# A change to a kernel

A Trainium2 kernel in raw Bass. Each change is traced through the code before it is run; then its result is given, and at the end why.

## The inputs

From the reference program:

~~~python
D_MODEL = 1024
BATCH = 1
SEQ = 1024
DEPTH = 1
GLA_HEADS = 4
GLA_DK = 64
GLA_DV = 128
GLA_QK_WIDTH = GLA_HEADS * GLA_DK
GLA_WIDTH = GLA_HEADS * GLA_DV
GATE_RANK = 16
GATE_NORMALIZER = 16.0
CHUNK = 64
CONV_WIDTH = D_MODEL // 2
CONV_GROUPS = 8
CONV_K = 3
MIX_WIDTH = GLA_WIDTH + CONV_WIDTH
D_FF = int(math.ceil(8 * D_MODEL / 3 / 256) * 256)
NORM_EPS = 1e-6
COL_Q = GLA_QK_WIDTH
COL_K = GLA_QK_WIDTH
COL_V = GLA_WIDTH
COL_G = GLA_WIDTH
COL_A = GATE_RANK
COL_CB = CONV_WIDTH
COL_CC = CONV_WIDTH
COL_CH = CONV_WIDTH
IN_COLS = COL_Q + COL_K + COL_V + COL_G + COL_A + COL_CB + COL_CC + COL_CH
CHUNK_2 = 128
A_WIDTH = D_MODEL
A_GROUPS = 8
A_GROUP_DIM = A_WIDTH // A_GROUPS
N_HEADS = 16
HEAD_DIM = 64
B_WIDTH = N_HEADS * HEAD_DIM
DILATED_PATTERNS = ((128, 1), (512, 4), (2048, 16))
BLOCK = 128
N_BRANCHES = 2
EPS = 1e-6
NEG_INF = -1e30
IN_COLS_2 = 3 * A_WIDTH + 4 * B_WIDTH + N_BRANCHES * D_MODEL
_drawn_inputs = setup_inputs
def setup_inputs(seed=0):
    out = dict(first_inputs(seed))
    for name, value in second_inputs(seed + 1).items():
        if name != "x":
            out[name + "_2"] = value
    return out
def setup_inputs(seed=0):
    import zlib
    import numpy as np
    out = dict(_drawn_inputs(seed))
    spreads = {}
    factors = {'b_gate': 8.0,
     'gla_norm_g': 6.447,
     'norm2_g': 4.673,
     'norm_f_g': 2.711,
     'b_s_2': 8.289,
     'g_v_2': 24.472}
    for name, (base, spread) in spreads.items():
        noise = np.random.default_rng([zlib.crc32(name.encode()), seed]).standard_normal(out[name].shape)
        drawn = base * np.exp(spread * noise) if base else spread * noise
        out[name] = __import__('jax').numpy.asarray(drawn.astype(out[name].dtype))
    for name, factor in factors.items():
        out[name] = (out[name] * factor).astype(out[name].dtype)
    return out
~~~

## The kernel

This version passes the check below. Parts that the changes do not touch are left out, as marked.

~~~python
import concourse.bass as bass
from concourse import mybir
from contextlib import ExitStack
import numpy as np
P = 128
D = 1024
S = 1024
KT = D // P
HALF = 512
EPS = 1e-6
GLA_HEADS, DK, DV, CHUNK, RANK = 4, 64, 128, 64, 16
NCH = S // CHUNK
NBLK = S // P
# ... lines 14 to 80 left out
class Pair:
# ... lines 82 to 89 left out
    def index(self, per=1, k=0):
        return self.count(per, k)
# ... lines 92 to 116 left out
def steps(text, before=True, done=True, head=True, first=True):
# ... lines 118 to 126 left out
AT_O = (13, 15, 18, 20)
# ... lines 128 to 133 left out
def two_blocks(nc, xT, weights, vecs, gate_up, mix_w, mix_b, dist, logm, ident, out):
# ... lines 135 to 138 left out
    with ctx:
        at = {}
        top = (nc.sbuf_base + 63) // 64 * 64
        def place(name, cols, dt=f32, offset=None, rows=P):
            nonlocal top
            shape = [rows] + (list(cols) if isinstance(cols, (list, tuple)) else [cols])
            size = 4 * int(np.prod(shape[1:]))
            if offset is None:
                offset, top = top, top + (size + 63) // 64 * 64
            at[name] = offset
            return nc.alloc_sbuf_tensor_at(name, shape, dt, offset=offset)
        XH = place("x_hi", [KT, S], f32r)
        XL = place("x_lo", [KT, S], f32r)
        WK = place("work", [20, S])
        XR = place("residual", [KT, S])
        wk, xr = at["work"], at["residual"]
# ... lines 155 to 158 left out
        IDN = place("identity", P)
        ONES = place("ones", P)
        R = place("rstd", S)
        RT = place("rstd_tokens", [4, NBLK])
# ... lines 163 to 169 stand in the diff
        ML = place("m_lo", [8, S], f32r, wk + 8 * 4 * S)
        VS = [place(f"gla_v_states{h}", [NCH, DV], f32, (xr, wk + U_V * 4096)[h // 2] + h % 2 * 8192)
              for h in range(GLA_HEADS)]
        KS = place("gla_k_s", [2, S], f32, xr + 4 * 4096)
# ... lines 174 to 180 stand in the diff
        VT = place("att_v", S, f32, xr + 8192)
        QS = place("att_q_split", S, f32r, xr + 12288)
        KH = place("att_k_hi", S, f32r, xr + 16384)
        KL = place("att_k_lo", S, f32r, xr + 20480)
        VHL = place("att_v_split", [2, NBLK, P], f32r, xr + 24576)
        DIST = place("distances", S, f32, wk)
        LOGM = place("log_counts", S, f32, wk + 4096)
        PB0 = place("att_p_early", [4, HALF], f32, wk + 2 * 4096)
# ... lines 189 to 201 left out
        WS = place("w_sums", [4, 4, P], f32, wk + 14 * 4096)
        GATE = WK[:, 16]
        UB = place("p1_p6", HALF, f32, wk + 19 * 4096)
        XSUM = place("x_sum", [4, HALF], f32, wk + 18 * 4096)
        B7, B5, B1, B6 = 2, 3, 0, 1
        ONE, TWO = WK[:, 16], WK[:, 17]
        VTOK, AVSUM = WK[:, 18], WK[:, 18]
        MIXES = place("mix_slices", [2, 2, P], f32, wk + 19 * 4096 + 2048)
# ... lines 210 to 215 stand in the diff
        def psum(name, shape):
            return ctx.enter_context(nc.psum_tensor(name, shape, f32))
        PD = psum("dense", [P, 2, S])
        PA = psum("aux", [P, 4, HALF])
# ... lines 220 to 227 left out
        def sem(name):
            return ctx.enter_context(nc.semaphore(name))
        x_in = [sem(f"x_in{k}") for k in range(KT)]
        vec_in, tab_in, gat_in = sem("vec_in"), sem("tab_in"), [sem("gat_in0"), sem("gat_in1")]
# ... lines 232 to 235 left out
        sq, acc, ss, rr, rt = sem("sq"), sem("acc"), sem("ss"), sem("rr"), sem("rt")
        dg, spr, rs = sem("diagonal"), sem("spread"), sem("rstd_there")
        a_there, last_half = sem("a_there"), sem("last_half")
# ... lines 239 to 241 left out
        s_t, m_t, mh, m_ready = sem("silu_done"), sem("m_t"), sem("mh"), sem("m_ready")
        z_mm, z_abs, z_add, ga, gd = sem("z_mm"), sem("z_abs"), sem("z_add"), sem("gla_act"), sem("gla_dve")
# ... lines 244 to 250 stand in the diff
        w_sel = sem("w_sel")
        sp_x, sp_mx, sp_t = sem("sp_x"), [sem(f"sp_mx{n}") for n in range(KT // 2)], [sem("sp_t0"), sem("sp_t1")]
# ... lines 253 to 276 left out
        SQ_NORM2, SQ_F, SQ_V, SQ_END = 8, 16, 32, 40
# ... lines 278 to 311 left out
        def bank(b):
# ... lines 313 to 327 left out
        def _(sp):
# ... lines 329 to 333 left out
            def loads(c, n):
                if n >= 2:
                    with sp.Fori(0, n // 2) as i:
                        load(Unit(c, i, 2))
                        load(Unit(c + 1, i, 2))
                if n % 2:
                    load(Unit(c + n - 1))
            for k in range(KT):
# ... lines 342 to 351 stand in the diff
                    loads(24, 2)
                if k >= 6:
                    sp.wait_ge(x_ready, 8 + k - 6 + 1)
                sp.dma_start(XR[:, k], xT[k]).then_inc(x_in[k], 16)
            loads(26, U_DUO - 26)
# ... lines 357 to 439 left out
            sp.dma_start(DIST[:], dist).then_inc(tab_in, 16)
            sp.dma_start(LOGM[:], logm).then_inc(tab_in, 16)
# ... lines 442 to 503 left out
            for t in range(2):
                tok = slice(t * HALF, (t + 1) * HALF)
                for k in range(KT):
                    if t and k in STORED_BY_ACT:
                        continue
                    if k in ENDED_BY_ACT:
                        sp.wait_ge(fin_act, len(ENDED_BY_ACT) * t + ENDED_BY_ACT.index(k) + 1)
                    else:
                        sp.wait_ge(fin, ENDED_BY_DVE.index(k) + len(ENDED_BY_DVE) * t + 1)
                    sp.dma_start(out[k][:, tok], XR[:, k, tok]).then_inc(outs, 16)
            sp.wait_ge(outs, 16 * 2 * KT)
        @block.gpsimd
        def _(pool):
# ... lines 517 to 529 left out
            pool.memset(ONES[:], 1.0).then_inc(consts, 1)
            for u in range(2, U_OUT + 2):
                split(Unit(u))
                if u == 3:
                    pool.wait_ge(rs, 1)
                    pool.memset(RESET, 1.0).then_inc(g_const, 1)
                    pool.wait_ge(g_const, 1)
                    pool.memset(RESET.rearrange("p (c t) -> p c t", t=CHUNK)[:, :, 0:1], 0.0).then_inc(g_const, 1)
# ... lines 538 to 548 left out
            def lo_half(p, i):
# ... lines 550 to 552 left out
                pool.tensor_tensor(WL[:, h // 2, at4], quarter(p, i), WH[:, h // 2, at4].bitcast(f32),
                                   ALU.subtract).then_inc(*((d_lo, 1) if i < 6 else (w_lo, 2)))
# ... lines 555 to 592 left out
        def _(pe):
            def unit(u, H=XH, L=XL, nk=KT, ready=None, between=None, half=None, banks=None):
# ... lines 595 to 601 left out
                for g, (t, k) in enumerate(order):
# ... lines 603 to 608 left out
                    tok = slice(t * HALF, (t + 1) * HALF)
                    hi, lo = (H[k][:, tok], L[k][:, tok]) if isinstance(H, list) else (H[:, k, tok], L[:, k, tok])
# ... lines 611 to 626 left out
            def token_sums(count, src, bank=0, blocks=range(NBLK)):
                pe.wait_ge(acc, count)
                for b in blocks:
# ... lines 630 to 640 stand in the diff
            pe.wait_ge(consts, 1)
            for _ in range(WARM):
                pe.matmul(PA[:, 3, 0:P], ONES[:], ONES[:], start=True, stop=True)
            def rank_part(k):
# ... lines 645 to 647 left out
                for t in range(2):
                    tok = slice(t * HALF, (t + 1) * HALF)
# ... lines 650 to 654 left out
            def q_part(k):
# ... lines 656 to 658 left out
                for t in range(2):
                    tok = slice(t * HALF, (t + 1) * HALF)
                    dst = PD[:, 1, tok]
                    pe.matmul(dst, WH[:, 1, k], XH[:, k, tok], start=(k == 0), stop=False)
                    pe.matmul(dst, WH[:, 1, k], XL[:, k, tok], start=False, stop=False)
                    last = pe.matmul(dst, WL[:, 1, k], XH[:, k, tok], start=False, stop=(k == KT - 1))
                if k == KT - 1:
                    last.then_inc(mm_done, 1)
            for k in range(KT + LAG):
                if k < KT:
                    rank_part(k)
# ... lines 670 to 681 stand in the diff
                    src = KS[:, n // 2]
                    pe.wait_ge(gd, 11 + 2 * (n // 2))
# ... lines 684 to 705 left out
            def scores(j):
# ... lines 707 to 709 left out
                else:
                    pe.wait_ge(sc_cp, 2)
                    pe.wait_ge(o_rd, 2)
                for b in range(NBLK):
                    tok = slice(b * P, (b + 1) * P)
                    for p in range(2):
                        rows = slice(p * DK, (p + 1) * DK)
# ... lines 717 to 719 left out
            def outputs(h):
                pe.wait_ge(q_put, h + 1)
                pe.wait_ge(sc_cp, 2 * (h // 2) + 2)
                if h:
                    pe.wait_ge(o_rd, h)
                for c in range(NCH):
                    last = pe.matmul(PA[:, 2 + c // 8, c % 8 * CHUNK:(c % 8 + 1) * CHUNK], VS[h][:, c],
                                     SC[:, h % 2, c // 2, c % 2 * CHUNK:(c % 2 + 1) * CHUNK],
# ... lines 728 to 739 stand in the diff
                    gate_logits()
                for n in AT_TURN.get(u, ()):
                    turn(n)
                if u in AT_KV:
                    chunk_products(AT_KV.index(u))
                if u in AT_NORM:
                    norm_sums(AT_NORM.index(u))
                if u in AT_SCORES:
                    scores(AT_SCORES.index(u))
                if u in AT_O:
                    outputs(AT_O.index(u))
            unit(Unit(U_OUT), H=MIX_H, L=MIX_L, ready=(x_ready, 8))
# ... lines 752 to 758 stand in the diff
                pe.wait_ge(*product(p, i, d_hi, w_hi))
                pe.wait_ge(*product(p, i, d_lo, w_lo))
                h = half(p, i)
                for j in range(4):
                    wh, wl = WH[:, h // 2, 4 * (h % 2) + j], WL[:, h // 2, 4 * (h % 2) + j]
                    pe.matmul(bank(b), wh, hi[:, j], start=(first and j == 0), stop=False, skip_group_check=True)
                    pe.matmul(bank(b), wh, lo[:, j], start=False, stop=False, skip_group_check=True)
                    last = pe.matmul(bank(b), wl, hi[:, j], start=False, stop=(j == 3), skip_group_check=True)
# ... lines 767 to 811 left out
            for n, tiles in enumerate(DOWN_TILES):
                of = [kept(8 * n + k) for k in range(tiles)]
                his, los = [h for h, _ in of], [x for _, x in of]
                unit(Unit(U_DOWN + 8 * n), H=his, L=los, nk=tiles, ready=(m_ready, 8 * n),
                     banks=None if n else ([(joined, 4 * DUOS)], [(evac, U_DOWN)]))
                for m in range(1, 8):
# ... lines 818 to 824 stand in the diff
                pe.wait_ge(avn, g + 1)
                if g:
                    pe.wait_ge(v_tc, 2 * g)
                for b in range(NBLK):
                    last = pe.transpose(PA[:, b // 4, b % 4 * P:(b % 4 + 1) * P],
                                        XR[:, g, b * P:(b + 1) * P], IDN[:])
                    if b % 4 == 3:
                        last.then_inc(v_tp, 1)
            def mixing(g):
# ... lines 834 to 837 left out
                for b in range(NBLK):
                    last = pe.matmul(PA[:, 2 + b // 4, b % 4 * P:(b % 4 + 1) * P],
                                     VTOK[:, b * P:(b + 1) * P], MIXES[:, g % 2, 0],
                                     start=True, stop=True)
                last.then_inc(mix_mm, 1)
# ... lines 843 to 849 stand in the diff
            def v_transposes(pair, q):
                if q == 0:
                    pe.wait_ge(v_in, pair.count(16, 16))
                for b in range(4):
                    last = pe.transpose(PA[:, q, b * P:(b + 1) * P],
                                        VT[:, (4 * q + b) * P:(4 * q + b + 1) * P], IDN[:])
                last.then_inc(vt_tp, 1)
            def score_chunk(pair, m, n):
                i, c, w = chunks_of(m)[n]
                base, sb = steps_before(m), m % 2
                bank = 0 if sb and n % 2 else 2
# ... lines 861 to 873 left out
            def turn_p(pair, m, k):
                base, sb = steps_before(m), m % 2
                bank = k % 2 if sb else 1
# ... lines 877 to 886 left out
            def weigh_v(pair, m, k):
# ... lines 888 to 891 left out
                lo = max(0, k - 4 * sb) * P
# ... lines 893 to 922 left out
            def last_sums(t, of):
                pe.wait_ge(*((acc, SQ_END + KT - 1) if of == 0 else (sq, SQ_END + KT + t)))
# ... lines 925 to 929 left out
            def last_spread(t):
                pe.wait_ge(dg, 6 + t)
# ... lines 932 to 944 left out
        def _(act):
            def split(u):
# ... lines 947 to 951 left out
                act.copy(WH[:, u.slot], WR[:, u.slot]).then_inc(w_hi, 1)
# ... lines 953 to 959 left out
            def square(src, n, scale=1.0):
                if n >= 2:
                    act.wait_ge(acc, n - 1)
                act.activation(WK[:, TMP + n % 2], src, ACT.Square, scale=scale).then_inc(sq, 1)
            def root(n, cols=slice(0, NBLK)):
                act.wait_ge(rr, n)
                act.activation(RT[:, n % 4, cols], RT[:, n % 4, cols], ACT.Sqrt).then_inc(rt, 1)
            def rstd(n, dst=R[:], bank=0):
                act.wait_ge(spr, n)
                act.copy(dst, one(PA[:, bank:bank + 2])).then_inc(rs, 1)
# ... lines 970 to 972 left out
            for k in range(KT):
                act.wait_ge(x_in[k], 16)
                act.activation(XH[:, k], XR[:, k], ACT.Copy, scale=vec(V_G1 + k)).then_inc(xh, 1)
                if k == 0:
                    act.wait_ge(w_raw[0], 16)
                    act.copy(WH[:, 0, :, 0:RANK], WR[:, 0, :, 0:RANK]).then_inc(w_hi, 1)
                if k == 1:
                    act.wait_ge(w_raw[1], 16)
                    act.copy(WH[:, 1], WR[:, 1]).then_inc(w_hi, 1)
# ... lines 982 to 984 left out
            root(1)
            for u in range(1, U_OUT):
# ... lines 987 to 992 stand in the diff
                        act.activation(ZE[j], one(PA[:, 2 * j:2 * j + 2]), ACT.Abs, bias=vec(V_BG + j)
                                       ).then_inc(z_abs, 1)
# ... lines 995 to 1010 left out
                for n in AT_TURN.get(u, ()):
# ... lines 1012 to 1015 left out
                    if i < 2:
                        act.copy(KTOK[:, blocks, i * P:(i + 1) * P], src).then_inc(g_tc, 1)
                    else:
                        of = VS[i - 2][:].rearrange("p (b e) d -> p e b d", e=2)
                        act.copy(of[rows_v(0), 0, blocks], src[rows_v(0)])
                        act.copy(of[rows_v(1), 1, blocks], src[rows_v(1)]).then_inc(g_tc, 1)
# ... lines 1022 to 1025 left out
                if u in AT_SCORES:
                    for h in (2 * AT_SCORES.index(u), 2 * AT_SCORES.index(u) + 1):
# ... lines 1028 to 1031 left out
                        for e in range(2):
                            last = act.copy(SC[rows_s(e), h % 2, :, rows_v(e)], q[:, e])
                        last.then_inc(q_put, 1)
                if u in AT_O:
                    h = AT_O.index(u)
                    act.wait_ge(o_mm, h + 1)
                    act.copy(MIXED[h], one(PA[:, 2:4])).then_inc(o_cp, 1)
# ... lines 1039 to 1045 stand in the diff
                    act.activation(GT, GT, ACT.Sqrt).then_inc(o_rs, 1)
                for k in AT_SPLIT.get(u, ()):
# ... lines 1048 to 1051 left out
                    act.copy(MIX_H[k], MIXED[k]).then_inc(xh, 1)
            def hi_part(k, src, scale=None):
                if scale is None:
                    act.copy(XH[:, k], src).then_inc(xh, 1)
# ... lines 1056 to 1073 left out
            def hi_sum(n, src, sums=0):
                act.wait_ge(t_sum, sums + n + 1)
                act.copy(TX[:, n, 0], src).then_inc(t_hi, 1)
            def hi_again(e, t, p=0):
                act.wait_ge(mm_done, units_before(p))
                act.wait_ge(t_sum, 4 if p < DUOS else 8)
                tok = slice(t * HALF, (t + 1) * HALF)
                act.copy(XHV[:, e, :, tok], XV[:, e, :, tok]).then_inc(b_hi, 1)
            def hi_half(p, i):
# ... lines 1083 to 1086 left out
                if i in (0, 1, 3, 6):
                    act.wait_ge(w_sum, 4 * p + (0, 1, 3, 6).index(i) + 1)
# ... lines 1089 to 1093 left out
            def keep_p1(p):
                act.wait_ge(prod, 6 * p + 3)
                act.wait_ge(evac, units_before(p))
                act.copy(UB[:], bank(B1)).then_inc(p1_kept, 1)
            def silu_left(p):
                act.wait_ge(prod, 6 * p + 5)
                act.wait_ge(m_t, T_DUO + p)
                act.activation(GATE[:, 0:HALF], bank(B1), ACT.Silu).then_inc(p12, 1)
# ... lines 1102 to 1104 left out
            def m_hi(t):
# ... lines 1106 to 1117 left out
                act.copy(kept(t)[0], WK[:, 12 + t % 2]).then_inc(mh, 1)
# ... lines 1119 to 1165 left out
            act.copy(WH[:, u.slot], WR[:, u.slot]).then_inc(w_hi, 1)
# ... lines 1167 to 1325 left out
            def p_hi(pair, m, k):
                base, sb = steps_before(m), m % 2
                lo = max(0, k - 4 * sb) * P
                bank = k % 2 if sb else 1
# ... lines 1330 to 1333 left out
            def o_part(pair, m):
                act.wait_ge(pv, pair.count(24, steps_before(m) + 4 + 4 * (m % 2)))
                act.copy(OT[0:DH], PA[DH:P, 3]).then_inc(o_half, 1)
# ... lines 1337 to 1343 left out
            def store(pair, m):
                if m == 0:
                    act.wait_ge(ya_up, pair.count(1, 1))
                    act.dma_start(d_ya[pair.index()], MXL[:]).then_inc(sp_ya, 16)
                elif m >= 2:
                    act.wait_ge(g_act, pair.count(4, m + 1))
                    act.dma_start((d_ga, d_gb)[m - 2][pair.index()], GAB[:, m - 2]).then_inc(sp_t[m - 2], 16)
            def store_y(pair):
                act.wait_ge(yb_up, pair.count(1, 1))
                act.dma_start(d_yb[pair.index()], Y[:]).then_inc(sp_x, 16)
# ... lines 1354 to 1407 left out
            for k in range(KT):
# ... lines 1409 to 1416 left out
                act.activation(MH[:, k], WK[:, TMP + n % 2], ACT.Copy, scale=0.5).then_inc(mh, 1)
# ... lines 1418 to 1421 left out
            for k in range(KT):
# ... lines 1423 to 1426 left out
                if k < KT - 1:
                    act.wait_ge(evac, U_WO + k + 1)
                    act.activation(WK[:, 2 + n % 2], XR[:, k], ACT.Square).then_inc(sq, 1)
            act.preload_act_table(ACT.Sqrt)
            for t in range(2):
                tok = slice(t * HALF, (t + 1) * HALF)
                act.wait_ge(evac, U_WO + KT + t)
                act.activation(WK[:, 2 + n % 2, tok], XR[:, KT - 1, tok], ACT.Square).then_inc(sq, 1)
# ... lines 1435 to 1438 left out
                act.copy(R[:, tok], PA[:, 2]).then_inc(rs, 1)
            gains(1)
            for k in STORED_BY_ACT:
                if k in ENDED_BY_ACT:
                    act.wait_ge(fin_act, len(ENDED_BY_ACT) + ENDED_BY_ACT.index(k) + 1)
                else:
                    act.wait_ge(fin, len(ENDED_BY_DVE) + ENDED_BY_DVE.index(k) + 1)
                act.dma_start(out[k][:, HALF:S], XR[:, k, HALF:S]).then_inc(outs, 16)
        @block.vector
        def _(dve):
            def lo_part(k, src, n, scale=None, H=XH, L=XL, made=xh, ready=x_ready):
                dve.wait_ge(made, n)
                if scale is None:
                    dve.tensor_tensor(L[:, k], src, H[:, k].bitcast(f32), ALU.subtract).then_inc(ready, 1)
                else:
                    dve.scalar_tensor_tensor(L[:, k], src, scale, H[:, k].bitcast(f32),
                                             ALU.mult, ALU.subtract).then_inc(ready, 1)
# ... lines 1456 to 1463 left out
            def mean_recip(n, width=D, bank=0, cols=slice(0, NBLK)):
                dst = RT[:, n % 4, cols]
# ... lines 1466 to 1471 stand in the diff
                dve.tensor_tensor(dst[:, b0 * P:b1 * P].rearrange("p (b t) -> p b t", t=P),
                                  IDN[:].unsqueeze(1).to_broadcast([P, b1 - b0, P]),
                                  RT[:, n % 4, b0:b1].unsqueeze(2).to_broadcast([P, b1 - b0, P]),
                                  ALU.mult).then_inc(dg, 1)
            nonlocal_cv = [0]
            def chain(ins):
                nonlocal_cv[0] += 1
                ins.then_inc(cv, 1)
                dve.wait_ge(cv, nonlocal_cv[0])
# ... lines 1481 to 1485 left out
            dve.tensor_tensor(WH[:, 0, :, RANK:2 * RANK], WR[:, 0, :, 0:RANK], WH[:, 0, :, 0:RANK].bitcast(f32),
                              ALU.subtract).then_inc(w_lo, 1)
            for k in range(KT):
                lo_part(k, XR[:, k], k + 1, vec(V_G1 + k))
                if k == 1:
                    dve.wait_ge(w_hi, 2)
                    dve.tensor_tensor(WL[:, 1], WR[:, 1], WH[:, 1].bitcast(f32), ALU.subtract).then_inc(w_lo, 1)
            for k in range(KT):
                add_square(k, k == 0, WK[:, TMP + 2])
            def raw(u):
                dve.wait_ge(mm_done, u + 1)
                dve.tensor_copy(WK[:, u], PD[:, u]).then_inc(evac, 1)
            dve.wait_ge(mm_done, 1)
# ... lines 1499 to 1510 stand in the diff
                    E, Z, B = ZE[j], ZZ[j], ZB[j]
                    b3 = B.rearrange("p (c t) -> p c t", t=CHUNK)
                    e3 = E.rearrange("p (c t) -> p c t", t=CHUNK)
                    if stage == 1:
# ... lines 1515 to 1521 left out
                        dve.tensor_tensor(e3, b3[:, :, CHUNK - 1:CHUNK].to_broadcast([P, NCH, CHUNK]), b3,
                                          ALU.subtract).then_inc(gd, 1)
# ... lines 1524 to 1528 left out
            def gla_decays():
# ... lines 1530 to 1533 left out
                for j in range(2):
                    dve.wait_ge(ga, 3 + j)
                    dve.wait_ge(z_add, j + 1)
                    dve.scalar_tensor_tensor(ZZ[j], ZZ[j], 0.0, ZE[j], ALU.min, ALU.subtract).then_inc(gd, 1)
                dve.wait_ge(g_const, 2)
                for j in range(2):
                    dve.wait_ge(gd, 1 + j)
                    dve.tensor_tensor_scan(ZB[j], RESET, ZZ[j], 0.0, ALU.mult, ALU.add).then_inc(gd, 1)
# ... lines 1542 to 1554 left out
            def gla_scores(h):
# ... lines 1556 to 1560 left out
                for half in range(2):
                    rows = slice(half * CHUNK, (half + 1) * CHUNK)
                    last = dve.tensor_copy(SC[rows, h % 2, :, rows], ps[rows, :, rows])
                last.then_inc(sc_cp, 1)
            def gla_norm(h):
# ... lines 1566 to 1568 left out
                dve.tensor_scalar(GT, one(PA[:, 2:4]), 1.0 / DV, EPS, ALU.mult, ALU.add).then_inc(o_rd, 1)
            def gla_gate(h):
                O = MIXED[h]
                dve.wait_ge(o_rd, h + 1)
                dve.reciprocal(GT, GT).then_inc(o_rr, 1)
# ... lines 1574 to 1576 left out
                dve.scalar_tensor_tensor(O, O, vec(V_GN), GT, ALU.mult, ALU.mult).then_inc(g_out, 1)
            for u in range(U_OUT):
# ... lines 1579 to 1608 left out
                if u in AT_KV:
                    gla_states(AT_KV.index(u))
# ... lines 1611 to 1616 stand in the diff
                    gla_gate(AT_NORM.index(u - 1))
                for k in AT_SPLIT.get(u, ()):
                    dve.wait_ge(xh, 8 + k + 1)
                    dve.tensor_tensor(MIX_L[k], MIXED[k], MIX_H[k].bitcast(f32), ALU.subtract
# ... lines 1621 to 1624 left out
            for k in range(KT):
                dve.wait_ge(x_in[k], 32)
                add_to_residual(Unit(U_OUT + k), k)
# ... lines 1628 to 1634 stand in the diff
            def gated_tile(t):
                dve.wait_ge(evac, U_GU + 2 * t + 2)
                dve.wait_ge(s_t, t + 1)
                dve.tensor_tensor(m_buffer(t), GATE, m_buffer(t), ALU.mult).then_inc(m_t, 1)
            def lo_sum(n, src, sums=0):
                dve.wait_ge(t_hi, sums + n + 1)
                dve.tensor_tensor(TX[:, n, 1], src, TX[:, n, 0].bitcast(f32), ALU.subtract).then_inc(t_lo, 1)
            def lo_again(n, e, t):
                dve.wait_ge(b_hi, n + 1)
                tok = slice(t * HALF, (t + 1) * HALF)
                dve.tensor_tensor(XLV[:, e, :, tok], XV[:, e, :, tok], XHV[:, e, :, tok].bitcast(f32),
                                  ALU.subtract).then_inc(b_lo, 1)
            def weight_sums(p):
# ... lines 1648 to 1652 left out
                dve.tensor_tensor(WS[:, 0], a11, a21, ALU.subtract).then_inc(w_sum, 1)
                dve.tensor_tensor(WS[:, 1], a21, a22, ALU.add).then_inc(w_sum, 1)
                dve.wait_ge(w_sum, 4 * p + 2)
                dve.tensor_tensor(WS[:, 2], WS[:, 1], a11, ALU.subtract).then_inc(w_sum, 1)
# ... lines 1657 to 1659 left out
                dve.tensor_tensor(WS[:, 3], a12, WS[:, 2], ALU.subtract).then_inc(w_sum, 1)
            def m_lo(t):
                dve.wait_ge(mh, t + 1)
                hi, lo = kept(t)
                dve.tensor_tensor(lo, WK[:, 12 + t % 2], hi.bitcast(f32), ALU.subtract).then_inc(m_ready, 1)
# ... lines 1665 to 1674 left out
            dve.tensor_tensor(XSUM[:], b22, b12, ALU.subtract).then_inc(t_sum, 1)
            dve.wait_ge(t_sum, 1)
            dve.tensor_tensor(b12, b12, b11, ALU.subtract).then_inc(t_sum, 1)
# ... lines 1678 to 1681 left out
            dve.tensor_tensor(XSUM[:], b22, b12, ALU.subtract).then_inc(t_sum, 1)
# ... lines 1683 to 1688 left out
            dve.tensor_tensor(b12, b21, XSUM[:], ALU.subtract).then_inc(t_sum, 1)
# ... lines 1690 to 1700 left out
            for p in range(DUOS):
# ... lines 1702 to 1708 left out
                dve.tensor_tensor(UB[:], UB[:], bank(B6), ALU.add).then_inc(joined, 1)
# ... lines 1710 to 1712 left out
                dve.tensor_tensor(up[:, right], UB[:], bank(B7), ALU.add).then_inc(joined, 1)
                dve.wait_ge(joined, 4 * p + 2)
                dve.tensor_tensor(up[:, right], up[:, right], bank(B5), ALU.add).then_inc(joined, 1)
# ... lines 1716 to 1721 left out
                dve.tensor_tensor(up[:, left], UB[:], bank(B7), ALU.add).then_inc(joined, 1)
                dve.wait_ge(mm_done, U_DUO + 2 * p + 2)
                dve.tensor_tensor(GATE[:, right], UB[:], bank(B5), ALU.add).then_inc(evac, 2)
# ... lines 1725 to 1733 left out
            for n in range(3):
                for k in range(KT):
# ... lines 1736 to 1740 left out
                    if n == 2:
                        lo_part(k, XR[:, k], 24 + k + 1, GG[:, k:k + 1])
                        for t in range(2):
# ... lines 1744 to 1746 left out
                            if k == 0:
                                dve.tensor_copy(dst, WK[:, TMP + t]).then_inc(acc, 1)
                            else:
                                dve.wait_ge(acc, m - 1)
                                dve.tensor_tensor(dst, dst, WK[:, TMP + t], ALU.add).then_inc(acc, 1)
            mean_recip(3)
            V, U = RT[:, 0], RT[:, 3]
            dve.wait_ge(ss, 4)
            dve.wait_ge(rr, 3)
            chain(dve.scalar_tensor_tensor(V, PA[:, 2, 0:NBLK], 1.0 / D, U, ALU.mult, ALU.mult))
            chain(dve.tensor_scalar(V, V, EPS, None, ALU.add))
# ... lines 1758 to 1765 stand in the diff
                                         LOGM[:], ALU.mult, ALU.add).then_inc(bias, 1)
            def head_q(pair, h):
                dve.wait_ge(q_hi, pair.count(2, h + 1))
                dve.scalar_tensor_tensor(QS[DH:P], Q2[DH:P], DH ** -0.5, QS[DH:P].bitcast(f32),
                                         ALU.mult, ALU.subtract).then_inc(q_lo, 1)
            def head_k(pair, h):
                dve.wait_ge(k_hi, pair.count(2, h + 1))
                dve.tensor_tensor(KL[:], K2[:], KH[:].bitcast(f32), ALU.subtract).then_inc(k_lo, 1)
# ... lines 1774 to 1777 left out
            def gated_pair(q):
                k = au_tile(q)
                for n, (t, of) in enumerate(((k + 1, TWO), (k, ONE))):
# ... lines 1781 to 1784 left out
                    dve.tensor_tensor(XR[:, t], XR[:, t], of, ALU.mult).then_inc(mx_upd, 1)
# ... lines 1786 to 1792 left out
            dve.tensor_tensor(XSUM[:], b22, b12, ALU.subtract).then_inc(t_sum, 1)
            dve.wait_ge(t_sum, 5)
            dve.wait_ge(sp_right, 16)
            dve.tensor_tensor(b12, b12, b11, ALU.subtract).then_inc(t_sum, 1)
# ... lines 1797 to 1800 left out
            dve.tensor_tensor(XSUM[:], b22, b12, ALU.subtract).then_inc(t_sum, 1)
# ... lines 1802 to 1805 left out
            dve.tensor_tensor(b12, b21, XSUM[:], ALU.subtract).then_inc(t_sum, 1)
# ... lines 1807 to 1814 left out
            for q in range(V_DUOS):
                p, g = DUOS + q, group(q)
                if is_av(q - 1):
                    for k in (av_tile(q - 1), av_tile(q - 1) + 1):
                        add_square(SQ_V + k, k == 0, AVSUM)
                if is_au(q - 1):
                    gated_pair(q - 1)
                if g is not None:
                    if g == 0:
                        dve.wait_ge(rs, 5)
                    dve.scalar_tensor_tensor(XR[:, g], XR[:, g], vec(V_GV + g), R[:], ALU.mult, ALU.mult
# ... lines 1826 to 1832 stand in the diff
                dve.wait_ge(sp_t[1], puts(q))
                dve.wait_ge(joined, 4 * p + 1)
                dve.tensor_tensor(TWO[:, right], UB[:], bank(B7), ALU.add).then_inc(joined, 1)
                dve.wait_ge(joined, 4 * p + 2)
                dve.tensor_tensor(TWO[:, right], TWO[:, right], bank(B5), ALU.add).then_inc(joined, 1)
# ... lines 1838 to 1844 stand in the diff
                    head_k(Pair(0), 0)
                dve.wait_ge(prod, 6 * p + 6)
                dve.tensor_tensor(TWO[:, left], UB[:], bank(B7), ALU.add).then_inc(joined, 1)
                if g is not None:
                    dve.wait_ge(mix_mm, g + 1)
                    dve.tensor_tensor(XR[:, g].rearrange("p (b t) -> p b t", t=P),
                                      PA[:, 2:4].rearrange("p a (b t) -> p (a b) t", t=P),
                                      MIXES[:, g % 2, 1].unsqueeze(1).to_broadcast([P, NBLK, P]),
                                      ALU.add).then_inc(mixed, 1)
                if q == V_DUOS - 1:
                    dve.wait_ge(b_hi, 9)
                    dve.tensor_tensor(XLV[:, 0, :, right], RIGHT_IN[:], XHV[:, 0, :, right].bitcast(f32),
                                      ALU.subtract).then_inc(b_lo, 1)
                dve.wait_ge(mm_done, units_before(p) + 2)
                dve.wait_ge(sp_t[0], puts(q))
                dve.tensor_tensor(ONE[:, right], UB[:], bank(B5), ALU.add).then_inc(evac, 2)
# ... lines 1861 to 1864 left out
            def biased(pair, m, n):
# ... lines 1866 to 1868 left out
                bank = 0 if sb and n % 2 else 2
# ... lines 1870 to 1889 left out
            def p_lo(pair, m, k):
                base, sb = steps_before(m), m % 2
                lo = max(0, k - 4 * sb) * P
                bank = k % 2 if sb else 1
                dve.wait_ge(ph, pair.count(24, base + k + 1))
                dve.tensor_tensor(PL[:, k % 2, lo:HALF], PA[:, bank, lo:HALF],
                                  PH[:, k % 2, lo:HALF].bitcast(f32), ALU.subtract).then_inc(pl, 1)
# ... lines 1897 to 1909 left out
            def stage(pair, m, before=None, done=None, head=True):
                if m == 1 and not done:
                    dve.wait_ge(sp_mx[3], 32)
                for kind, n in steps(DVE_STEPS[m % 2], bool(before), bool(done), head, m < 2):
# ... lines 1914 to 1934 left out
                    elif kind == "v" and m == 1:
                        dve.wait_ge(v_hi, pair.count(2, n + 1))
                        blk = VHL[:, :, 4 * n:4 * n + 4].rearrange("p h b d -> p b h d")
                        dve.tensor_tensor(blk[:, :, :, DH:P],
                                          PA[:, n].rearrange("p (b h d) -> p b h d", h=2, d=DH),
                                          blk[:, :, :, 0:DH].bitcast(f32), ALU.subtract).then_inc(v_lo, 1)
# ... lines 1941 to 1985 left out
            def ended(t, tiles):
                tok = slice(t * HALF, (t + 1) * HALF)
# ... lines 1988 to 1990 left out
            for t in range(2):
                tok = slice(t * HALF, (t + 1) * HALF)
# ... lines 1993 to 2013 left out
def kernel(**inputs):
# ... lines 2015 to 2028 left out
    parts = [columns(a), columns(q), columns(k), columns(v), columns(g), conv, columns(f["w_out"][0])]
# ... lines 2030 to 2067 left out
~~~

## The check

Each version is built for the chip and then run in the instruction-level simulator with its race detector on. The run must end, and the outputs must be finite and agree with the reference within bounds. A version can fail by a data race, a semaphore race, a deadlock, NaN or inf, wrong values, a read of memory that it has not written, or a refusal by the build. The simulator fills memory that was never written with NaN and refuses most reads of bytes that still belong to an earlier tile. The race detector takes semaphore waits and drains, with what follows from them, as order. Queue order serves between TensorE's matmuls and transposes, except in the row-tile case below; on another engine it does not order a compute instruction's write after an earlier compute instruction's read, whatever the distance. It also counts as data races, when nothing orders them, two engines on one PSUM bank and 32-partition quadrant, reads included; two matmuls from different row tiles of one tiling mode into one bank and quadrant; and two Pool instructions in which different Q7 cores both read or both write the same 16 partitions, the cores being counted from each operand's start partition. A wait on an engine's compute instruction covers its earlier compute instructions. Most reads of SBUF or PSUM bytes last written under another tensor's name are refused, padding included.

## Change 1, to the kernel above

~~~diff
--- before.py
+++ after.py
@@ -163,7 +163,10 @@
         GG = place("gain_product", KT)
         DEC = place("chunk_decay", [GLA_HEADS, NCH])
         STAT = place("softmax_stats", [4, 4])
-        WGU = place("gate_up_w", 2 * P, rows=2 * RANK)
+        WGU = place("gate_up_split", 2 * P, f32r, rows=6 * RANK)
+        RTH = place("rstd_tokens_hi", NBLK, f32r)
+        RTL = place("rstd_tokens_lo", NBLK)
+        RR = place("rstd_split", S, f32r, at["rstd"])
         TMP = 16
         WARM, LAG = 18, 2
         MH = place("m_hi", [8, S], f32r, wk)
@@ -174,7 +177,7 @@
         SC = place("gla_scores", [2, NBLK, P], f32, xr + 4 * 4096)
         KTOK = place("gla_k_tokens", [NBLK, GLA_HEADS * DK], f32, xr + 6 * 4096)
         ZE, ZZ, ZB = ([WK[:, c + j] for j in range(2)] for c in (13, 15, 17))
-        RESET, GSQ, GT = WK[:, 19], WK[:, 18], WK[:, 19]
+        RESET, GT = WK[:, 19], WK[:, 19]
         MIXED = [XR[:, 6], XR[:, 7], WK[:, U_V], WK[:, U_V + 1], WK[:, 13], WK[:, 14], WK[:, 15], WK[:, 19]]
         Q2 = place("att_q", S, f32, xr)
         K2 = place("att_k", S, f32, xr + 4096)
@@ -210,6 +213,9 @@
         RIGHT_IN = place("x_even_right", [4, HALF], f32, wk + 4 * 4096)
         R1 = WK[:, 19]
         WKR = place("work_split", [20, S], f32r, wk)
+        RAW_UP = place("gate_up_w", 2 * P, f32, wk + 14 * 4096, rows=6 * RANK)
+        A_SPLIT = place("a_split", S, f32r, wk + 13 * 4096, rows=6 * RANK)
+        GSQ_RAW, GSQ_HI, GSQ_LO = WK[:, 0], WKR[:, 18], WKR[:, 0]
         MIX_H = [WKR[:, t] for t in (9, 10, 11, 12, 2, 3, 4, 7)]
         MIX_L = [WKR[:, t] for t in (0, 1, U_V, U_V + 1, 13, 14, 15, 19)]
         PBS = [PB0, PB1]
@@ -244,7 +250,8 @@
         g_tp, g_tc, kv_mm, st_c = sem("g_tp"), sem("g_tc"), sem("kv_mm"), sem("state_c")
         g_const, sc_mm, sc_cp, sc_sel, o_mm = sem("g_const"), sem("sc_mm"), sem("sc_cp"), sem("sc_sel"), sem("o_mm")
         o_cp, o_sq, o_ss, o_rr, o_rs = sem("o_cp"), sem("o_sq"), sem("o_ss"), sem("o_rr"), sem("o_rs")
-        o_rd = sem("o_rd")
+        o_rd, o_lo = sem("o_rd"), sem("o_lo")
+        a_hi, a_lo, g_up = sem("a_hi"), sem("a_lo"), sem("gate_up_split")
         g_silu, g_out, q_put = sem("g_silu"), sem("g_out"), sem("q_put")
         av_t, av_g, avn, v_tp, v_tc, mix_mm, mixed = (sem(n) for n in
             ("av_t", "av_g", "avn", "v_tp", "v_tc", "mix_mm", "mixed"))
@@ -342,10 +349,11 @@
                 sp.dma_start(XR[:, k], xT[k]).then_inc(x_in[k], 16)
                 if k < 2:
                     load(Unit(k))
-            for r in range(2):
-                sp.dma_start(WGU[r * RANK:(r + 1) * RANK], gate_up).then_inc(tab_in, 16)
+            loads(2, 2)
             sp.dma_start(IDN[:], ident).then_inc(tab_in, 16)
-            loads(2, 22)
+            for r in range(6):
+                sp.dma_start(RAW_UP[r * RANK:(r + 1) * RANK], gate_up).then_inc(tab_in, 16)
+            loads(4, 20)
             sp.wait_ge(o_mm, GLA_HEADS)
             for k in range(KT):
                 if k == 6:
@@ -630,11 +638,12 @@
                     last = pe.matmul(PA[:, bank, b:b + 1], src[:, b * P:(b + 1) * P], ONES[:, 0:1],
                                      start=True, stop=True)
                 last.then_inc(ss, 1)
-            def spread(n, diagonals, bank=0, halves=range(2)):
+            def spread(n, hi, lo, bank=0):
                 pe.wait_ge(dg, n)
-                for t in halves:
-                    last = pe.matmul(PA[:, bank + t], ONES[:], diagonals[:, t * HALF:(t + 1) * HALF],
-                                     start=True, stop=True)
+                for t in range(2):
+                    tok = slice(t * HALF, (t + 1) * HALF)
+                    pe.matmul(PA[:, bank + t], ONES[:].bitcast(f32r), hi[:, tok], start=True, stop=False)
+                    last = pe.matmul(PA[:, bank + t], ONES[:].bitcast(f32r), lo[:, tok], start=False, stop=True)
                 last.then_inc(spr, 1)
             def beside(**steps):
                 return lambda g: [f() for f in steps.get(f"g{g}", ())]
@@ -670,12 +679,13 @@
                 if k >= LAG:
                     q_part(k - LAG)
             def gate_logits():
-                pe.wait_ge(tab_in, 48)
-                pe.wait_ge(a_there, 1)
+                pe.wait_ge(g_up, 2)
+                pe.wait_ge(a_hi, 2)
+                pe.wait_ge(a_lo, 1)
                 for j in range(2):
                     for t in range(2):
                         last = pe.matmul(PA[:, 2 * j + t], WGU[:, j * P:(j + 1) * P],
-                                         WK[0:2 * RANK, 0, t * HALF:(t + 1) * HALF], start=True, stop=True)
+                                         A_SPLIT[:, t * HALF:(t + 1) * HALF], start=True, stop=True)
                     last.then_inc(z_mm, 1)
             def turn(n):
                 if n < 4:
@@ -728,12 +738,13 @@
                                      start=True, stop=True)
                 last.then_inc(o_mm, 1)
             def norm_sums(h):
-                pe.wait_ge(o_sq, h + 1)
+                pe.wait_ge(o_lo, h + 1)
                 for t in range(2):
-                    last = pe.matmul(PA[:, 2 + t], ONES[:], GSQ[:, t * HALF:(t + 1) * HALF],
-                                     start=True, stop=True)
+                    tok = slice(t * HALF, (t + 1) * HALF)
+                    pe.matmul(PA[:, 2 + t], ONES[:].bitcast(f32r), GSQ_HI[:, tok], start=True, stop=False)
+                    last = pe.matmul(PA[:, 2 + t], ONES[:].bitcast(f32r), GSQ_LO[:, tok], start=False, stop=True)
                 last.then_inc(o_ss, 1)
-            norm1 = {2: beside(g6=[lambda: token_sums(8, WK[:, TMP + 2])], g13=[lambda: spread(1, WK[:, TMP + 3])])}
+            norm1 = {2: beside(g6=[lambda: token_sums(8, WK[:, TMP + 2])], g13=[lambda: spread(1, WKR[:, TMP + 3], WKR[:, TMP + 2])])}
             for u in range(2, U_OUT):
                 unit(Unit(u), between=norm1.get(u))
                 if u == AT_Z:
@@ -752,7 +763,7 @@
             units(U_OUT + 1, 7, H=MIX_H, L=MIX_L)
             unit(Unit(U_GU), ready=(x_ready, 16),
                  between=beside(g8=[lambda: token_sums(16, WK[:, TMP + 2])],
-                                g12=[lambda: spread(2, WK[:, TMP + 3])]))
+                                g12=[lambda: spread(2, WKR[:, TMP + 3], WKR[:, TMP + 2])]))
             for u in range(U_GU + 1, U_DUO):
                 unit(Unit(u))
             def times(p, i, hi, lo, b, first):
@@ -818,7 +829,7 @@
                     unit(Unit(U_DOWN + 8 * n + m), H=his, L=los, nk=tiles)
             unit(Unit(U_W), ready=(x_ready, 24), between=beside(
                 g8=[lambda: token_sums(31, WK[:, TMP + 2]), lambda: token_sums(32, WK[:, TMP + 3], 2)],
-                g15=[lambda: spread(3, WK[:, 8]), lambda: spread(4, WK[:, TMP + 3], 2)]))
+                g15=[lambda: spread(3, WKR[:, 8], WKR[:, 10]), lambda: spread(4, WKR[:, TMP + 3], WKR[:, 11], 2)]))
             for d in range(1, V_DIRECT):
                 unit(Unit(U_W + d))
             def gating_transposes(g):
@@ -843,7 +854,7 @@
             for q in range(V_DUOS):
                 g, parts = group(q), {}
                 if q == 5:
-                    parts = dict(beside3=lambda: token_sums(SQ_V + 8, AVSUM), beside5=lambda: spread(5, VTOK))
+                    parts = dict(beside3=lambda: token_sums(SQ_V + 8, AVSUM), beside5=lambda: spread(5, WKR[:, 18], RR[:]))
                 elif g is not None:
                     parts = dict(beside2=lambda: gating_transposes(g), beside5=lambda: mixing(g))
                 pair_of_units(DUOS + q, **parts)
@@ -987,6 +998,9 @@
                 split(Unit(u + 2))
                 if u == 2:
                     rstd(1)
+                    act.wait_ge(a_there, 1)
+                    for r in (0, 4 * RANK):
+                        act.copy(A_SPLIT[r:r + 2 * RANK], WK[0:2 * RANK, 0]).then_inc(a_hi, 1)
                 if u == AT_Z:
                     act.wait_ge(z_mm, 2)
                     for j in range(2):
@@ -1039,7 +1053,9 @@
                     act.wait_ge(o_cp, h + 1)
                     if h:
                         act.wait_ge(o_ss, h)
-                    act.activation(GSQ, MIXED[h], ACT.Square).then_inc(o_sq, 1)
+                    act.activation(GSQ_RAW, MIXED[h], ACT.Square).then_inc(o_sq, 1)
+                    act.wait_ge(o_sq, 2 * h + 1)
+                    act.copy(GSQ_HI, GSQ_RAW).then_inc(o_sq, 1)
                 if u - 1 in AT_NORM:
                     h = AT_NORM.index(u - 1)
                     act.wait_ge(o_rr, h + 1)
@@ -1466,6 +1482,17 @@
                 dve.wait_ge(ss, n)
                 chain(dve.tensor_scalar(dst, PA[:, bank, cols], 1.0 / width, EPS, ALU.mult, ALU.add))
                 dve.reciprocal(dst, dst).then_inc(rr, 1)
+            def diagonals_split(n, hi, lo):
+                dve.wait_ge(rt, n)
+                if n > 1:
+                    dve.wait_ge(dg, n - 1)
+                chain(dve.tensor_copy(RTH[:], RT[:, n % 4]))
+                chain(dve.tensor_tensor(RTL[:], RT[:, n % 4], RTH[:].bitcast(f32), ALU.subtract))
+                for dst, of in ((hi, RTH[:].bitcast(f32)), (lo, RTL[:])):
+                    last = dve.tensor_tensor(dst.rearrange("p (b t) -> p b t", t=P),
+                                             IDN[:].unsqueeze(1).to_broadcast([P, NBLK, P]),
+                                             of.unsqueeze(2).to_broadcast([P, NBLK, P]), ALU.mult)
+                last.then_inc(dg, 1)
             def diagonals(n, dst, blocks=range(NBLK)):
                 dve.wait_ge(rt, n)
                 b0, b1 = blocks[0], blocks[-1] + 1
@@ -1499,12 +1526,20 @@
             dve.tensor_copy(WK[0:2 * RANK, 0], PD[0:2 * RANK, 0]).then_inc(evac, 1)
             raw(1)
             mean_recip(1)
-            dve.wait_ge(tab_in, 48)
-            diagonals(1, WK[:, TMP + 3])
+            dve.wait_ge(tab_in, 112)
+            diagonals_split(1, WKR[:, TMP + 3], WKR[:, TMP + 2])
+            dve.tensor_copy(WGU[:], RAW_UP[:]).then_inc(g_up, 1)
+            dve.wait_ge(g_up, 1)
+            low = slice(4 * RANK, 6 * RANK)
+            dve.tensor_tensor(WGU[low], RAW_UP[low], WGU[low].bitcast(f32), ALU.subtract).then_inc(g_up, 1)
             dve.wait_ge(evac, 2)
             dve.wait_ge(rs, 1)
             for u, rows in ((0, slice(0, 2 * RANK)), (1, slice(0, P))):
                 dve.tensor_tensor(WK[rows, u], WK[rows, u], R[rows], ALU.mult).then_inc(a_there, 1)
+            dve.wait_ge(a_there, 1)
+            dve.wait_ge(a_hi, 1)
+            dve.tensor_tensor(A_SPLIT[2 * RANK:4 * RANK], WK[0:2 * RANK, 0], A_SPLIT[0:2 * RANK].bitcast(f32),
+                              ALU.subtract).then_inc(a_lo, 1)
             def gla_gates(stage):
                 for j in range(2):
                     q, k = WK[:, U_Q + j], WK[:, U_K + j]
@@ -1611,6 +1646,10 @@
                 if u in AT_SCORES:
                     for p in range(2):
                         gla_scores(2 * AT_SCORES.index(u) + p)
+                if u in AT_O:
+                    h = AT_O.index(u)
+                    dve.wait_ge(o_sq, 2 * h + 2)
+                    dve.tensor_tensor(GSQ_LO, GSQ_RAW, GSQ_HI.bitcast(f32), ALU.subtract).then_inc(o_lo, 1)
                 if u in AT_NORM:
                     gla_norm(AT_NORM.index(u))
                 if u - 1 in AT_NORM:
@@ -1628,7 +1667,7 @@
                 lo_part(k, XR[:, k], 16 + k + 1, vec(V_G2 + k))
                 add_square(SQ_NORM2 + k, k == 0, WK[:, TMP + 2])
             mean_recip(2)
-            diagonals(2, WK[:, TMP + 3])
+            diagonals_split(2, WKR[:, TMP + 3], WKR[:, TMP + 2])
             dve.wait_ge(rs, 2)
             dve.tensor_tensor(GG[:], vec(V_GF, KT), vec(V_H2, KT), ALU.mult).then_inc(gd, 1)
             dve.wait_ge(gd, GD_ALL + 1)
@@ -1758,8 +1797,8 @@
             chain(dve.reciprocal(V, V))
             chain(dve.tensor_tensor(V, V, U, ALU.mult))
             dve.sem_inc(rr, 1)
-            diagonals(3, WK[:, 8])
-            diagonals(4, WK[:, TMP + 3])
+            diagonals_split(3, WKR[:, 8], WKR[:, 10])
+            diagonals_split(4, WKR[:, TMP + 3], WKR[:, 11])
             dve.wait_ge(rs, 4)
             def head_bias(pair, h):
                 dve.scalar_tensor_tensor(BH[:], DIST[:], VEC[:, bass.ds(pair.index(2, V_SL + h), 1)],
@@ -1826,7 +1865,7 @@
                                              ).then_inc(avn, 1)
                 if q == 5:
                     mean_recip(5)
-                    diagonals(5, VTOK)
+                    diagonals_split(5, WKR[:, 18], RR[:])
                 dve.wait_ge(prod, 6 * p + 4)
                 dve.wait_ge(p1_kept, p + 1)
                 dve.tensor_tensor(UB[:], UB[:], bank(B6), ALU.add).then_inc(joined, 1)
@@ -1838,7 +1877,7 @@
                 if q < V_DUOS - 1:
                     weight_sums(p + 1)
                 else:
-                    dve.wait_ge(tab_in, 80)
+                    dve.wait_ge(tab_in, 144)
                     dve.wait_ge(d_lo, 6 * p + 2)
                     head_bias(Pair(0), 0)
                     head_q(Pair(0), 0)
~~~

### Trace

1. Inventory in diff order.
- Buffers: WGU becomes f32r with 96 rows. RTH, RTL and RR (on the bytes of `rstd`) are new.
- `GSQ` goes. RAW_UP (slot 14), A_SPLIT (slot 13), GSQ_RAW and GSQ_LO (slot 0) and GSQ_HI (slot 18) arrive.
- Semaphores o_lo, a_hi, a_lo and g_up are added.
- SP loads units 2 and 3, then IDN, then six copies of gate_up.
- `spread` becomes two f32r matmuls per bank. `gate_logits` contracts 96 rows. `norm_sums` uses hi and lo.
- The `spread` calls take second operands in slots 18, 10 and 11 and in RR.
- ACT fills A_SPLIT and makes GSQ_HI. DVE gains `diagonals_split`, the WGU split, the A_SPLIT low part and GSQ_LO.
- The tab_in waits move from 48 to 112 and from 80 to 144.

2. Do the tab_in totals match? IDN plus six copies is 7·16 = 112. DIST and LOGM bring it to 144. Each wait needs the full total of everything issued so far, so no subset of DMAs can meet it early.

3. Can the reordered loads starve DVE? `loads(2, 2)` runs `sp.Fori(0, 1)` and loads units 2 and 3, and `loads(4, 20)` covers 4 to 23, so the set 2..23 is unchanged. Any reuse wait inside `load` is left out. The visible splits of units 0 and 1 come before DVE's wait for 112, so no cycle shows.

4. Is the 96-row product arithmetically right? A_SPLIT rows 0–31 and 64–95 are hi, rows 32–63 lo. WGU rows 0–63 are hi and rows 64–95 are `RAW_UP - WGU`. The sum is hi·hi + lo·hi + hi·lo. Each 32-row group holds gate_up twice, matching the two RANK halves in WK slot 0. RAW_UP rows 0..95 are all written by the six DMAs, and the A_SPLIT rows by two ACT copies and one DVE subtract, so no row is unwritten.

5. Are operands legal across quadrants? The A_SPLIT subtract has both inputs at partition 0 and its output at 32. The WGU subtract has everything at 64. Both keep their two SBUF inputs in one quadrant, as the Trainium skill asks of VectorE. ACT copies 0–31 to 64–95 with 32-aligned starts.

6. Ordering around A_SPLIT. ACT waits `a_there, 1`. DVE waits a_there 1 and a_hi 1 (the r = 0 copy), then writes rows 32–63. PE waits a_hi 2, a_lo 1, g_up 2. The in-place WGU subtract follows `dve.wait_ge(g_up, 1)`. ZE[0] and ZE[1] take slots 13 and 14 over, but ACT writes them after `z_mm, 2`, hence after PE's reads and, through g_up 2, after DVE's reads of RAW_UP. Whether an earlier unit's evacuation lands in 13 or 14 is in omitted lines.

7. Could ACT's new wait cycle? At u = 2 ACT finishes `rstd(1)`, raising rs to 1; DVE waits `rs, 1` and raises a_there; ACT goes on, raising a_hi; DVE subtracts. The chain ends.

8. `diagonals_split`, n = 1: RTH is chained, RTL is chained, then two products, the second raising dg. PE's wait on dg covers the first product too. For n = 2 to 5 `dve.wait_ge(dg, n - 1)` orders the rewrite of RTH and RTL after the previous products read them. dg still rises by one per call, so `dg, 6 + t` holds.

9. Slot 18 is both the token-sum source and the lo diagonal. Does the write beat PE's read? `mean_recip` waits `ss, n`, raised on the last token-sum matmul. That orders n = 1 and 2, and slot 18 as AVSUM for n = 5. For n = 3 and 4, `dve.wait_ge(ss, 4)` lies inside U_W, after the down products, so PE's reads in slots 10 and 11 are over. RESET in slot 19 is memset after `rs, 1`, so after spread 1.

10. RR covers R. PE reads RR, raises spr 5, then ACT rewrites R by `rstd` and DVE reads it after `rs, 5`, so each name is written before it is read. Any reader of the old R close before q = 5 is in omitted lines.

11. PSUM: `spread` gives each bank start=True then start=False on the same columns, with one group per bank. `norm_sums` does the same. No accumulation is cut off.

12. GSQ for h = 0: ACT writes GSQ_RAW (o_sq 1), waits 1, writes GSQ_HI (o_sq 2). DVE waits 2 and overwrites slot 0 under `work_split`; PE waits o_lo 1 and reads that name. For h = 1 ACT waits `o_ss, 1`, writes under `work` again, o_sq reaches 3 then 4. For h = 3 the values are 7 and 8, o_lo 4. Earlier reads of slot 0 for A_SPLIT precede z_mm, which ACT waited for. Names and order hold.

13. Can DVE's o_sq wait deadlock? At u = 15 it needs ACT's square, which needs o_mm 2, for which PE needs `o_rd, 1` from gla_norm(0). That is safe if AT_NORM[0] is below 15, and a unit lies between each pair 13, 15, 18, 20. AT_NORM's values are omitted. `gla_gate(h)` still writes MIXED[h] after PE's sums, which follow the square.

14. Does slot 0 collide with MIX_L[0]? That operand is also WKR slot 0. If split k = 0 came before the last AT_O, u = 20, GSQ_RAW would overwrite it. AT_SPLIT is omitted, so nothing shown establishes this.

15. `ONES[:].bitcast(f32r)` reads bytes a Pool memset wrote as f32. 1.0 needs no rounding, and the tensor's name is unchanged. The Trainium skill does not say whether a builder check asks for an f32r producer. Net allocation growth is about 128 bytes; the full total cannot be formed.

16. Weighing: every shown new read has its writer, its name and a wait. The riskiest new access is GSQ_RAW in slot 0; its PE side is closed by `act.wait_ge(o_ss, h)`, while its AT_SPLIT side stays unseen. A pass is the likelier forecast, with slot reuse and the f32r bitcast as the remaining doubts.

Verdict before the run: it passes the check (chance of passing: 64 in 100).

### Result

The version passed the check. It also gave the right result on a Trainium2 chip.

## Why change 1 passed

A near version read memory that it had not written, or went out of bounds:

~~~text
RuntimeError: Attempt to read data for sbuf tensor ones_split_68 (id: 25) accessed memory that's potentially conflicting with
  - ones_58 (line 149, 
~~~

From that version to this one:

~~~diff
--- before.py
+++ after.py
@@ -168,5 +168,4 @@
         RTL = place("rstd_tokens_lo", NBLK)
         RR = place("rstd_split", S, f32r, at["rstd"])
-        ONER = place("ones_split", P, f32r, at["ones"])
         TMP = 16
         WARM, LAG = 18, 2
@@ -644,6 +643,6 @@
                 for t in range(2):
                     tok = slice(t * HALF, (t + 1) * HALF)
-                    pe.matmul(PA[:, bank + t], ONER[:], hi[:, tok], start=True, stop=False)
-                    last = pe.matmul(PA[:, bank + t], ONER[:], lo[:, tok], start=False, stop=True)
+                    pe.matmul(PA[:, bank + t], ONES[:].bitcast(f32r), hi[:, tok], start=True, stop=False)
+                    last = pe.matmul(PA[:, bank + t], ONES[:].bitcast(f32r), lo[:, tok], start=False, stop=True)
                 last.then_inc(spr, 1)
             def beside(**steps):
@@ -743,6 +742,6 @@
                 for t in range(2):
                     tok = slice(t * HALF, (t + 1) * HALF)
-                    pe.matmul(PA[:, 2 + t], ONER[:], GSQ_HI[:, tok], start=True, stop=False)
-                    last = pe.matmul(PA[:, 2 + t], ONER[:], GSQ_LO[:, tok], start=False, stop=True)
+                    pe.matmul(PA[:, 2 + t], ONES[:].bitcast(f32r), GSQ_HI[:, tok], start=True, stop=False)
+                    last = pe.matmul(PA[:, 2 + t], ONES[:].bitcast(f32r), GSQ_LO[:, tok], start=False, stop=True)
                 last.then_inc(o_ss, 1)
             norm1 = {2: beside(g6=[lambda: token_sums(8, WK[:, TMP + 2])], g13=[lambda: spread(1, WKR[:, TMP + 3], WKR[:, TMP + 2])])}
@@ -1486,4 +1485,6 @@
             def diagonals_split(n, hi, lo):
                 dve.wait_ge(rt, n)
+                if n > 1:
+                    dve.wait_ge(dg, n - 1)
                 chain(dve.tensor_copy(RTH[:], RT[:, n % 4]))
                 chain(dve.tensor_tensor(RTL[:], RT[:, n % 4], RTH[:].bitcast(f32), ALU.subtract))
~~~

The easiest place to break was the all-ones operand of the new f32r matmuls. `pool.memset(ONES[:], 1.0).then_inc(consts, 1)` writes those bytes under the name of `ONES`, and `pe.wait_ge(consts, 1)` orders that write before PE's reads.

Both `spread` and `norm_sums` now read `ONES[:].bitcast(f32r)`. This changes the element type and leaves the tensor as it is, so the reader's name is the writer's name. The value 1.0 needs no rounding.

The near version placed a second tensor on the same bytes, `ONER = place("ones_split", P, f32r, at["ones"])`, and read `ONER[:]` in both helpers. No printed line writes `ONER`. Its run was refused with a read of `ones_split_68` that conflicts with `ones_58`, which names exactly this pair. The deciding rule is the check's: most reads of bytes last written under another tensor's name are refused.

The other aliases obey that rule. `RR`, `GSQ_HI` and `GSQ_LO` are each written under the name by which PE reads them. `R` is rewritten by `act.copy(dst, one(PA[:, bank:bank + 2]))` before DVE reads it.

The refusal concerns names. The near version was not run on a chip.

The trace in hindsight. The forecast was right. Step 15 decided it: the bitcast reads bytes that the Pool memset wrote and "the tensor's name is unchanged". Step 16 nevertheless ranked `GSQ_RAW` in slot 0 as the riskiest access and kept the bitcast as a doubt.



Steps 3, 6, 10, 13 and 14 left questions to omitted lines: the reuse waits in `load`, evacuations into slots 13 and 14, late readers of the old `R`, and the values of `AT_NORM` and `AT_SPLIT`. The pass settles these for the check; on step 15's builder question it shows only that the build accepted the f32r read of this memset tensor. The correct chip run is separate evidence for the result there.

To carry over. When a matmul operand is given a second dtype, check whether it is read through a new tensor placed on the old bytes or as a bitcast of the tensor that was written. Under this check, most reads under a name other than the writer's are refused.
